# A change to a kernel

A Trainium2 kernel in raw Bass. Each change is traced through the code before it is run; then its result is given, and at the end why.

## The inputs

From the reference program:

~~~python
D_MODEL = 1024
BATCH = 1
SEQ = 512
DEPTH = 2
DEC_BATCH = 1
DEC_SEQ = 32
PAST_LEN = 128
CHUNK = 64
Q_BLOCK = 128
N_A_LAYERS = DEPTH // 2
N_B_LAYERS = DEPTH - N_A_LAYERS
SB_HEAD_DIM = 64
SB_HEADS = D_MODEL // SB_HEAD_DIM
SB_WIDTH = SB_HEADS * SB_HEAD_DIM
MLA_NOPE = 128
MLA_ROPE = 64
MLA_V = 128
MLA_QK = MLA_NOPE + MLA_ROPE
MLA_HEADS = D_MODEL // MLA_V
MLA_WIDTH = MLA_HEADS * MLA_V
KV_LORA = D_MODEL // 2
Q_LORA = D_MODEL // 2
ROPE_THETA = 10000.0
EPS = 1e-6
NEG_BIG = -1e30
kernel_name = "sb_mla_yoco_stream_step"
_drawn_inputs = setup_inputs
def setup_inputs(seed: int = 0) -> dict:
    key = jax.random.key(seed)
    ks = iter(jax.random.split(key, 32))
    def nrm(shape, scale=1.0):
        return jax.random.normal(next(ks), shape, jnp.float32) * scale
    def gain(shape):
        return 1.0 + 0.1 * nrm(shape)
    d = D_MODEL
    return {
        "x_prompt": nrm((BATCH, SEQ, d)),
        "x_sample": nrm((DEC_BATCH, DEC_SEQ, d)),
        "cache_sb_k": nrm((N_A_LAYERS, DEC_BATCH, PAST_LEN, SB_HEADS, SB_HEAD_DIM)),
        "cache_sb_v": nrm((N_A_LAYERS, DEC_BATCH, PAST_LEN, SB_HEADS, SB_HEAD_DIM)),
        "cache_mla_latent": nrm((DEC_BATCH, PAST_LEN, KV_LORA)),
        "cache_mla_kpe": nrm((DEC_BATCH, PAST_LEN, MLA_ROPE)),
        "g_pre_a": gain((N_A_LAYERS, d)),
        "w_in_a": nrm((N_A_LAYERS, d, 4 * SB_WIDTH), d ** -0.5),
        "g_q_a": gain((N_A_LAYERS, SB_HEAD_DIM)),
        "g_k_a": gain((N_A_LAYERS, SB_HEAD_DIM)),
        "w_o_a": nrm((N_A_LAYERS, SB_WIDTH, d), SB_WIDTH ** -0.5),
        "g_kv": gain((d,)),
        "w_kv_a": nrm((d, KV_LORA + MLA_ROPE), d ** -0.5),
        "g_kv_a": gain((KV_LORA,)),
        "g_kpe": gain((MLA_ROPE,)),
        "w_kv_b": nrm((KV_LORA, MLA_HEADS * (MLA_NOPE + MLA_V)), KV_LORA ** -0.5),
        "g_knope": gain((MLA_NOPE,)),
        "g_pre_b": gain((N_B_LAYERS, d)),
        "w_in_b": nrm((N_B_LAYERS, d, Q_LORA + MLA_WIDTH), d ** -0.5),
        "g_qa": gain((N_B_LAYERS, Q_LORA)),
        "w_q_b": nrm((N_B_LAYERS, Q_LORA, MLA_HEADS * MLA_QK), Q_LORA ** -0.5),
        "g_qn": gain((N_B_LAYERS, MLA_NOPE)),
        "g_qp": gain((N_B_LAYERS, MLA_ROPE)),
        "w_o_b": nrm((N_B_LAYERS, MLA_WIDTH, d), MLA_WIDTH ** -0.5),
        "g_final": gain((d,)),
    }
def setup_inputs(seed=0):
    import zlib
    import numpy as np
    out = dict(_drawn_inputs(seed))
    spreads = {}
    factors = {'g_q_a': 3.416, 'g_knope': 8.0, 'g_pre_b': 5.516, 'g_qa': 8.0, 'g_qn': 8.0, 'g_qp': 8.0}
    for name, (base, spread) in spreads.items():
        noise = np.random.default_rng([zlib.crc32(name.encode()), seed]).standard_normal(out[name].shape)
        drawn = base * np.exp(spread * noise) if base else spread * noise
        out[name] = __import__('jax').numpy.asarray(drawn.astype(out[name].dtype))
    for name, factor in factors.items():
        out[name] = (out[name] * factor).astype(out[name].dtype)
    return out
~~~

## The kernel

This version passes the check below. Parts that the changes do not touch are left out, as marked.

~~~python
from contextlib import ExitStack
import numpy as np
import concourse.bass as bass
from concourse import mybir
F32 = mybir.dt.float32
F32R = mybir.dt.float32r
BF16 = mybir.dt.bfloat16
ALU = mybir.AluOpType
ACT = mybir.ActivationFunctionType
AX = mybir.AxisListType
P = 128
D = 1024
KD = D // P
SEQ, SMP, PAST = 512, 32, 128
NT = SEQ // P
TT = NT + 1
TOK = SEQ + SMP
HALF = TOK // 2
FLAT = KD * TOK + P - SMP
HD = 64
NP = D // P
# ... lines 22 to 25 left out
MP = NH // 2
# ... lines 27 to 34 left out
EPS = 1e-6
BIG = -1e30
G_OA, G_LAT, G_KPE, G_QA, G_GATE, G_D, G_OB = NP, NP + 2, NP + 3, NP + 4, NP + 5, NP + 7, NP + 7 + MP
LA = 320
LB = KV + ROPE - LA
PIECES = 4
COLS = {g: KD * 512 for g in range(G_OB + 2)}
COLS[G_LAT], COLS[G_KPE] = KD * LA, KD * LB
for _g in range(G_D, G_OB):
    COLS[_g] = KL * WD
UA = 1 + 2 * NT
UNIT_A = [None] + [(h, i) for i in reversed(range(NT)) for h in range(2)]
OA = 1 + NT
# ... lines 48 to 56 left out
DVE_A = [("C", 0), ("N", 0), ("C", 1), ("S", 0), ("N", 1), ("D", 0), ("O", 0), ("C", 2), ("W", 0), ("D", 1), ("C", 3),
         ("N", 2), ("M", 0), ("N", 3), ("O", 1), ("D", 2), ("D", 3), ("O", 2), ("G", 0), ("O", 3), ("W", 1), ("V", 0),
         ("W", 2), ("W", 3), ("G", 1), ("O", 4), ("H", 0)]
START_A = [("C", 0), ("N", 0), ("C", 1), ("N", 1), ("W", 0), ("X", 0), ("C", 2), ("N", 2), ("W", 1), ("X", 1), ("C", 3),
           ("N", 3), ("W", 2), ("M", 0), ("X", 2), ("G", 0), ("X", 3), ("W", 3), ("V", 0), ("X", 4), ("G", 1), ("Z", 0)]
# ... lines 62 to 74 stand in the diff
CD = len(CHUNKS)
CHUNK_D = {s: n for n, s in enumerate(CHUNKS)}
TURN = {"B": "Z", "Q": "X", "K": "Y"}
# ... lines 78 to 134 left out
def build(nc, a, out, scratch):
    x_p = a["x_prompt"][0].rearrange("(t p) d -> p t d", p=P)
    x_s = a["x_sample"][0]
# ... lines 138 to 151 left out
    with ExitStack() as ctx:
        base = (nc.sbuf_base + 63) // 64 * 64
# ... lines 154 to 165 left out
        def alias(name, shape, off, dt=F32):
            return place(name, shape, dt, off)
        ident = keep("ident", [P, P])
# ... lines 169 to 183 left out
        neg_half = keep("neg_half", [P, 4])
# ... lines 185 to 195 left out
        row_ss = keep("row_ss", [P, 3, TT])
        row_ms = keep("row_ms", [P, 3, TT])
        row_r = keep("row_r", [P, 3, TT])
        end_ms = keep("end_ms", [P, 8])
        half_ms, smp_ss, smp_ms, smp_r = end_ms[:, 0:NT], end_ms[:, 4:5], end_ms[:, 5:6], end_ms[:, 6:7]
# ... lines 201 to 203 left out
        raw = keep("raw", [P, KD * 512])
# ... lines 205 to 207 left out
        ht = [keep(f"ht{s}", [P, FLAT], F32R) for s in ("hi", "lo")]
# ... lines 209 to 214 stand in the diff
        vtok, o = alias("vtok", [P, 2, NT, P], o)
# ... lines 216 to 224 left out
        sgate, o = alias("sgate", [P, 2, TOK], o)
# ... lines 226 to 236 left out
        gated, o = alias("gated", [P, TOK], o)
        sq_s, o = alias("sq_s", [P, P], o)
        x2, o = alias("x2", [P, TT, D], o_s)
        xn, o = alias("xn", [P, TT, D], o)
        dump, _ = alias("dump", [P, D], o)
# ... lines 242 to 285 left out
        same = alias("same", [P, P], top - 512)[0]
        ys = alias("ys", [P, 2, P], top - 1536)[0]
        g_ys = alias("g_ys", [P, 2, P], top - 2560)[0]
        assert o_prob <= top - 2560
        bank = [ctx.enter_context(nc.psum_tensor(f"bank{b}", [P, 512], F32)) for b in range(8)]
        XTB = [(bank[4], bank[5]), (bank[2], bank[3])]
        LAB, QAB = [bank[2], bank[0], bank[1]], [bank[1], bank[0]]
        PRJ, SCR, TRB, OUT, XB = bank[0:2], bank[2:4], bank[4:6], bank[6], bank[7]
        def sem(name):
            return ctx.enter_context(nc.semaphore(name))
        s_hi = sem("s_hi")
        s_lo = sem("s_lo")
        s_raw = [sem(f"s_raw{j}") for j in range(PIECES)]
# ... lines 299 to 309 left out
        s_glo = sem("s_glo")
        s_x2d = [sem(f"s_x2d{i}") for i in range(TT)]
        s_rows_g = sem("s_rows_g")
        s_x2sum = sem("s_x2sum")
        s_x2out = sem("s_x2out")
        s_ct = sem("s_ct")
        s_latc = sem("s_latc")
        s_latn = sem("s_latn")
# ... lines 318 to 332 left out
        s_stay = sem("s_stay")
# ... lines 334 to 337 left out
        s_odone = sem("s_odone")
        s_gcol = sem("s_gcol")
        s_xn = sem("s_xn")
# ... lines 341 to 351 left out
        s_ghi = sem("s_ghi")
        s_zeros_b = sem("s_zeros_b")
        s_yprod = sem("s_yprod")
        s_ct_lo = sem("s_ct_lo")
        s_ct_hi = sem("s_ct_hi")
# ... lines 357 to 362 stand in the diff
        s_lata = sem("s_lata")
# ... lines 364 to 381 left out
        s_row_ss = sem("s_row_ss")
# ... lines 383 to 393 left out
        s_same = sem("s_same")
        s_ys_d = sem("s_ys_d")
# ... lines 396 to 404 left out
        s_row_ms = sem("s_row_ms")
        s_row_r = sem("s_row_r")
# ... lines 407 to 418 left out
        def raw_count(g):
            return 32 * (g + 1)
# ... lines 421 to 423 left out
        def acol(t, k, tile, width=TOK):
            return t[:, k * width + tile * P:k * width + tile * P + P]
        def row_tiles(g, j, slot, cols):
            m, n = gain_row(g)
# ... lines 428 to 433 stand in the diff
            return qn2[:, sl, 2 * NOPE:QR].rearrange("p (h s d) -> p h s d", h=2, s=2)[:, :, s, :]
        def three(eng, dst, pairs, ready=None):
            n = len(pairs)
            for k, (st, mv) in enumerate(pairs):
# ... lines 438 to 445 left out
        def _(sp):
            def load_group(g, piece, js=range(PIECES)):
                for j in js:
                    if not isinstance(g, int) or g:
                        known = isinstance(g, int)
                        split = j + 1
                        if known:
                            split = max(split, min(PIECES, -(-(j + 1) * COLS[g] // COLS[g - 1])))
                        sp.wait_ge(s_hi, PIECES * (g - 1) + split)
# ... lines 455 to 460 stand in the diff
                v = raw[:, :].rearrange("p (k f c) -> p k f c", k=KD, f=4)
                load_group(g, lambda j: [(v[:, k, :, :], w_in[:, k, :, bass.ds(g * P, P)])
                                         for k in (2 * j, 2 * j + 1)], js)
            def load_cols(g, w, c0, n, js=range(PIECES)):
# ... lines 465 to 553 left out
            sp.wait_ge(s_glo, NP)
            sp.wait_ge(s_kout, 16 * NP)
# ... lines 556 to 562 stand in the diff
                             (sin_t[:, :, :], a["rope_sin"].rearrange("(t p) d -> p t d", p=P))]:
                sp.dma_start(dst, src).then_inc(s_rope_d, 16)
            sp.dma_start(g_lat[:, :], a["g_kv_a"].rearrange("(a n) -> a n", a=1).to_broadcast([P, KV])).then_inc(s_rows_g, 16)
# ... lines 566 to 577 stand in the diff
            load_late(G_QA)
            for i, t in enumerate(ORDER):
                n = P if t < NT else SMP
                sp.wait_ge(s_latn, i + 1)
# ... lines 582 to 589 left out
            sp.dma_start(g_fin[:, :], a["g_final"].rearrange("(a n) -> a n", a=1).to_broadcast([P, D])).then_inc(s_gfin, 16)
            g_by_group = a["g_final"].rearrange("(a h j c) -> a h j c", a=1, h=2, j=4)
# ... lines 592 to 599 stand in the diff
            sp.wait_ge(s_latout, 32 * TT)
            for t in range(NT):
                sp.dma_start(x2e[:, t, :], scratch[t * P:(t + 1) * P, :]).then_inc(s_x2in[t], 16)
            y_by_group = y_s[0].rearrange("t (h j c) -> t h j c", h=2, j=4)
            sp.wait_ge(s_ys_n, 1)
            for j in range(4):
                sp.dma_start(y_by_group[:, :, j, :], ys[j * SMP:(j + 1) * SMP, :, :]).then_inc(s_yout, 16)
# ... lines 607 to 613 left out
        def _(pe):
            def weights(g):
                pe.wait_ge(s_hi, PIECES * (g + 1))
                pe.wait_ge(s_lo, PIECES * (g + 1))
            def piece(g, kn=KD):
                def ready(k):
                    if k * PIECES % kn == 0:
                        pe.wait_ge(s_hi, PIECES * g + k * PIECES // kn + 1)
                        pe.wait_ge(s_lo, PIECES * g + k * PIECES // kn + 1)
                return ready
            def sample_k(k):
                for j in range(3):
                    mm = pe.matmul(XB[j * SMP:(j + 1) * SMP, 0:P], hs[:, k, :],
                                   raw[:, k * 512 + j * P:k * 512 + (j + 1) * P], start=(k == 0), stop=(k == KD - 1),
                                   skip_group_check=True)
# ... lines 629 to 713 left out
            def out_a(p, par, o):
# ... lines 715 to 730 left out
                for j in range(i + 1):
                    for h in range(2):
                        r = slice(h * HD, (h + 1) * HD)
                        mm = pe.matmul(OUT[r, i * P:(i + 1) * P], vtok[:, par, j, r], wt[:, i % 2, j, h, :],
# ... lines 735 to 758 stand in the diff
                            proj_a(q, qpar, n)
                            if not att and n + 3 < NT:
                                turn_x(n + 3)
                        elif what == "M" and not (isinstance(q, int) and q + 1 >= NP):
# ... lines 763 to 778 left out
            def turn_x(t):
# ... lines 780 to 782 left out
                for j in range(2):
                    if begun(2 * (i - 2) + j + 1):
                        pe.wait_ge(s_xt_lo, 2 * (i - 2) + j + 1)
                    for k in range(KD // 2):
                        K = j * KD // 2 + k
# ... lines 788 to 806 left out
            pe.wait_ge(s_dve_c, CA * NP)
            pe.wait_ge(s_xev, XA * NP)
            step_a(7, 1, ahead=False)
            def residual(n, ks=range(KD)):
                for k in ks:
                    mm = residual_k(n, k)
# ... lines 813 to 850 stand in the diff
                    ([acol(ht[m], k, ORDER[i]) for m in range(2)], [wcol(G_LAT, m, k, 0, LA, LA) for m in range(2)])
                    for k in range(KD)], piece(G_LAT) if i == 0 else None).then_inc(s_lata, 1)
            def lat_b(i):
                if begun(i - 1):
                    pe.wait_ge(s_latn, i - 1)
                if i == 1:
                    pe.wait_ge(s_ct_lo, 2 * (TT - 1))
# ... lines 858 to 860 left out
            def lat_turn(i):
# ... lines 862 to 868 left out
                if i < TT:
                    pe.wait_ge(s_latn, i + 1)
# ... lines 871 to 873 left out
                for k in range(KL):
# ... lines 875 to 883 stand in the diff
            lat_b(2)
            pe.wait_ge(s_ct_lo, 2 * TT)
# ... lines 886 to 1107 left out
            for t in range(NT):
# ... lines 1109 to 1111 left out
                mm.then_inc(s_yprod, 1)
                if t == 0:
                    pe.wait_ge(s_same, 8)
                    pe.wait_ge(s_ys_ss, 1)
                    pe.matmul(XB[:, 2 * P:2 * P + 1], same[:, :], smp_ss[:, :], start=True,
                              stop=True).then_inc(s_ys_fold, 1)
        def last_reader(g):
# ... lines 1119 to 1125 stand in the diff
                return s_latm, TT
            if g == G_GATE + 1:
                return s_latm, 2 * TT
            return s_proj, CA * NP + NH * (g - G_D + 1)
        def last_reader_d(h):
            if isinstance(h, int) and h < 0:
# ... lines 1132 to 1138 stand in the diff
            return t[:, j * KD // 2 * TOK:(j + 1) * KD // 2 * TOK].rearrange(
# ... lines 1140 to 1145 stand in the diff
                n = cols // PIECES
                act.wait_ge(s_raw[j], raw_count(g))
                if gain_row(g):
                    for hi, _, w, scale in row_tiles(g, j, slot, cols):
                        last = nc.scalar.activation(hi, w, ACT.Copy, scale=scale)
                    last.then_inc(s_hi, 1)
                    return
                c = slice(j * n, (j + 1) * n)
                nc.scalar.activation(whi[slot][:, c], raw[:, c], ACT.Copy).then_inc(s_hi, 1)
            def split_group(g):
                if g > 1:
                    sem, n = last_reader(g)
                    act.wait_ge(sem, n)
                for j in range(PIECES):
                    split_piece(g, j, g % 2, COLS[g])
            def square_x(t):
# ... lines 1162 to 1165 left out
                nc.scalar.activation(dump_x[0:n, :], x_in[0:n, t, :], ACT.Square,
                                     accum_out=row_ss[0:n, 0, t:t + 1]).then_inc(s_row_ss, 1)
# ... lines 1168 to 1236 left out
            def stay_a(p, par, u):
# ... lines 1238 to 1242 left out
                nc.scalar.activation(stay[0:r, ub, SEQ - n:SEQ], SCR[ub][0:r, 0:n], ACT.Sigmoid,
                                     scale=-1.0).then_inc(s_stay, 1)
            def wtev_a(p, par, u):
                ub = (par + u) % 2
                act.wait_ge(s_tr, UA * p + u + 1)
                if u == 0:
                    if begun(OA * (p - 1) + 1):
                        act.wait_ge(s_av, OA * (p - 1) + 1)
                    nc.scalar.activation(wts[:, :, :],
                                         TRB[ub][:, 0:2 * P].rearrange("p (j c) -> p j c", j=2)[:, :, 0:2 * SMP],
                                         ACT.Copy).then_inc(s_wtev, 1)
# ... lines 1254 to 1259 left out
                nc.scalar.activation(wt[:, i % 2, 0:i + 1, h, :],
                                     TRB[ub][:, 0:(i + 1) * P].rearrange("p (j c) -> p j c", j=i + 1),
# ... lines 1262 to 1268 stand in the diff
                        q, qpar = p + 1, 1 - par
# ... lines 1270 to 1304 left out
            step_a(6, 0)
# ... lines 1306 to 1342 stand in the diff
                if t != NT:
                    nc.scalar.activation(turned(latt[0], lat_slot(t), P), bank[4][:, :].rearrange("p (k c) -> p k c", k=KL),
                                         ACT.Copy).then_inc(s_lat_hi, 1)
# ... lines 1346 to 1349 left out
                nc.scalar.activation(dst, bank[5][:, 0:n], ACT.Copy).then_inc(s_kpet_e, 1)
            def qa_hi(t):
                n = P
                act.wait_ge(s_latx, LT + t + 1)
                nc.scalar.activation(turned(qat[0], t, n, width=SEQ),
                                     bank[4][:, :].rearrange("p (k c) -> p k c", k=KL)[:, :, 0:n],
                                     ACT.Copy).then_inc(s_lat_hi, 1)
# ... lines 1357 to 1361 left out
            def square_b(i):
                act.wait_ge(s_latm, i + 1)
                b = bank[3 + 3 * (i % 2)]
# ... lines 1365 to 1371 stand in the diff
            lat_hi(0)
            square_a(3)
            split_late(G_QA, 0)
# ... lines 1375 to 1384 left out
            for t in range(TT):
                act.wait_ge(s_latm, TT + t + 1)
                act.wait_ge(s_lat_ss, TT + t)
                nc.scalar.activation(sqc[:, :], QAB[t % 2][:, :], ACT.Square,
                                     accum_out=lat_ss[:, TT + t, 0:1]).then_inc(s_lat_ss, 1)
# ... lines 1390 to 1531 left out
        def _(pool):
            def split_piece(g, j, slot, cols):
                n = cols // PIECES
                c = slice(j * n, (j + 1) * n)
                pool.wait_ge(s_hi, PIECES * g + j + 1)
                nc.gpsimd.tensor_tensor(wlo[slot][:, c], raw[:, c], whi[slot][:, c].bitcast(F32),
                                        ALU.subtract).then_inc(s_lo, 1)
            def split_group(g):
                if g > 1:
                    sem, n = last_reader(g)
                    pool.wait_ge(sem, n)
                for j in range(PIECES):
                    split_piece(g, j, g % 2, COLS[g])
# ... lines 1545 to 1573 left out
            nc.gpsimd.affine_select(out=seen[:, SEQ - P:SEQ], in_=seen[:, SEQ - P:SEQ], compare_op=ALU.is_gt, fill=1.0,
                                    base=0, pattern=[[-1, P]], channel_multiplier=1).then_inc(s_masks, 1)
            for h in range(2):
                r = slice(h * SMP, (h + 1) * SMP)
                pool.wait_ge(s_masks, 4 + h)
                nc.gpsimd.affine_select(out=seen_s[r, PAST:SKEY], in_=seen_s[r, PAST:SKEY], compare_op=ALU.is_gt,
                                        fill=1.0, base=0, pattern=[[-1, SMP]],
                                        channel_multiplier=1).then_inc(s_masks, 1)
# ... lines 1582 to 1590 left out
            def sample_r(g):
                r = slice(0, 2 * SMP)
                pool.wait_ge(s_smp_ms, g + 1)
                nc.gpsimd.tensor_tensor(rstd_s[r, :], msq_s[r, :], neg_half[r, 0:2], ALU.pow).then_inc(s_smp_r, 1)
            def step_a(p, par, att=True, ahead=True):
                for what, n in DVE_A if att else START_A:
# ... lines 1597 to 1600 left out
                    elif what == "M" and ahead and not (isinstance(p, int) and p + 2 >= NP):
                        sample_r(p + 2)
# ... lines 1603 to 1617 stand in the diff
                if n < TT:
                    nc.gpsimd.tensor_tensor(lat_ss[:, n, 0:1], lat_ss[:, n, 0:1], lat_ss[:, n, 2:3],
                                            ALU.add).then_inc(s_lat_sum, 1)
                    pool.wait_ge(s_lat_sum, n + 1)
                nc.gpsimd.tensor_scalar(lat_ms[:, n, 0:1], lat_ss[:, n, 0:1], 1.0 / KV, EPS,
                                        ALU.mult, ALU.add).then_inc(s_lat_ms, 1)
# ... lines 1624 to 1649 left out
            def rope_lo(q, t):
                pool.wait_ge(s_qhi, NT * q + t + 1)
                nc.gpsimd.tensor_tensor(rope_part(t % 2, 1), pe_tmp2[:, 0, :].rearrange("p (h d) -> p h d", h=2),
                                        rope_part(t % 2, 0), ALU.subtract).then_inc(s_qlo, 1)
# ... lines 1654 to 1658 left out
                        rope_lo(p + 1, CHUNKS[n][1])
# ... lines 1660 to 1671 stand in the diff
                                        ALU.add).then_inc(s_half_ms, 1)
            def second_half(t):
                pool.wait_ge(s_half_ss, NT + t + 1)
                pool.wait_ge(s_half_ms, NT + t)
                nc.gpsimd.tensor_scalar(row_ms[:, 2, t:t + 1], row_ss[:, 2, t:t + 1], 1.0 / D, half_ms[:, t:t + 1],
                                        ALU.mult, ALU.add).then_inc(s_half_ms, 1)
                pool.wait_ge(s_half_ms, NT + t + 1)
                nc.gpsimd.tensor_tensor(row_r[:, 2, t:t + 1], row_ms[:, 2, t:t + 1], neg_half[:, 0:1],
                                        ALU.pow).then_inc(s_row_r, 1)
# ... lines 1681 to 1688 left out
        def _(dve):
# ... lines 1690 to 1707 left out
            def split_piece(g, j, slot, cols):
                n = cols // PIECES
                c = slice(j * n, (j + 1) * n)
                dve.wait_ge(s_hi, PIECES * g + j + 1)
                if gain_row(g):
                    for hi, lo, w, scale in row_tiles(g, j, slot, cols):
                        last = v.scalar_tensor_tensor(out=lo, in0=w, scalar=scale, in1=hi.bitcast(F32), op0=ALU.mult,
                                                      op1=ALU.subtract)
                    last.then_inc(s_lo, 1)
                    return
                v.tensor_tensor(wlo[slot][:, c], raw[:, c], whi[slot][:, c].bitcast(F32),
                                ALU.subtract).then_inc(s_lo, 1)
            def split_late(g, j):
                if j == 0:
                    sem, n = last_reader(g)
                    dve.wait_ge(sem, n)
                split_piece(g, j, g % 2, COLS[g])
# ... lines 1725 to 1741 left out
            v.tensor_scalar(g_s[0:SMP, :, :], g_s[0:SMP, :, :], HD ** -0.5, None, ALU.mult).then_inc(s_gscale, 1)
# ... lines 1743 to 1749 stand in the diff
                dve.wait_ge(s_sqd, NT * q + c + 1)
                if begun(NT * q + c - 1):
                    dve.wait_ge(s_rs, NT * q + c - 1)
                v.tensor_reduce(ssq[:, sl, :], sq[:, :].rearrange("p (a d) -> p a d", a=4), AX.X,
                                ALU.add).then_inc(s_msq_d, 1)
                dve.wait_ge(s_msq_d, NT * q + c + 1)
                v.tensor_scalar(msq[:, sl, :], ssq[:, sl, :], 1.0 / HD, EPS, ALU.mult, ALU.add).then_inc(s_mean, 1)
# ... lines 1757 to 1796 left out
            def weight_a(p, par, u):
# ... lines 1798 to 1804 left out
                dve.wait_ge(s_left, UA * p + u + 1)
                if begun(UA * p + u - 1):
                    dve.wait_ge(s_tr, UA * p + u - 1)
                v.tensor_tensor(wgt[0:r, ub, 0:n], left[0:r, ub, SEQ - n + 1:SEQ + 1], left[0:r, ub, SEQ - n:SEQ],
                                ALU.subtract).then_inc(s_wgt, 1)
            def gate_out(p, par, o):
                dve.wait_ge(s_av, OA * p + o + 1)
                if o == 0:
                    if begun(p):
# ... lines 1814 to 1823 stand in the diff
                        if not att and n + 3 < NT:
# ... lines 1825 to 1857 left out
                step_a(2 * i + 2, 0)
# ... lines 1859 to 1887 stand in the diff
            def rotary_norm(src, r, gain):
# ... lines 1889 to 1917 left out
            def qa_lo(t):
# ... lines 1919 to 1925 left out
                v.tensor_tensor(turned(qat[1], t, n, width=SEQ),
                                bank[4][:, :].rearrange("p (k c) -> p k c", k=KL)[:, :, 0:n],
# ... lines 1928 to 1934 stand in the diff
                dve.wait_ge(s_lat_r, i + 1)
# ... lines 1936 to 1938 left out
                v.scalar_tensor_tensor(out=lat[:, t, LA:KV], in0=b[:, 0:KV - LA], scalar=lat_r[:, i, 0:1],
                                       in1=g_lat[:, LA:KV], op0=ALU.mult, op1=ALU.mult).then_inc(s_latn, 1)
# ... lines 1941 to 2128 left out
            dve.wait_ge(s_lo, PIECES * (G_D + 1))
# ... lines 2130 to 2132 left out
            gated_lo(KD - 1)
            for j in range(1, PIECES):
# ... lines 2135 to 2141 stand in the diff
                for nh in range(2):
                    c = slice(nh * 512, (nh + 1) * 512)
                    v.scalar_tensor_tensor(out=x2e[:, t, c], in0=x2e[:, t, c], scalar=row_r[:, 2, t:t + 1],
                                           in1=g_fin[:, c], op0=ALU.mult, op1=ALU.mult).then_inc(s_yn, 1)
            def add_sample(nh):
# ... lines 2147 to 2153 stand in the diff
                add_y(t, 0)
# ... lines 2155 to 2157 left out
            v.tensor_scalar(smp_ms[:, :], XB[:, 2 * P:2 * P + 1], 1.0 / D, EPS, ALU.mult, ALU.add).then_inc(s_ys_ms, 1)
# ... lines 2159 to 2172 left out
def kernel(**inputs):
# ... lines 2174 to 2181 left out
    scratch = nc.dram_tensor("x2_scratch", (TT * P, D), F32, kind="Internal").ap()
# ... lines 2183 to 2185 left out
~~~

## The check

Each version is built for the chip and then run in the instruction-level simulator with its race detector on. The run must end, and the outputs must be finite and agree with the reference within bounds. A version can fail by a data race, a semaphore race, a deadlock, NaN or inf, wrong values, a read of memory that it has not written, or a refusal by the build. The simulator fills memory that was never written with NaN and refuses most reads of bytes that still belong to an earlier tile.

## Change 1, to the kernel above

~~~diff
--- before.py
+++ after.py
@@ -62,13 +62,13 @@
 PE_Z = [("S", 0), ("D", 0), ("R", 0), ("D", 1), ("T", 0), ("R", 1), ("T", 1), ("O", 0), ("R", 2), ("T", 2), ("D", 2),
         ("R", 3), ("O", 1), ("T", 3), ("R", 4), ("T", 4), ("D", 3), ("R", 5), ("O", 2), ("T", 5), ("R", 6), ("T", 6),
         ("R", 7), ("O", 3), ("R", 8), ("T", 7), ("R", 9), ("T", 8), ("R", 10), ("O", 4)]
-PE_Z += [("R", r) for r in range(11, 3 * (KD - 1))]
+PE_Z += [("J", 0)] + [("R", r) for r in range(11, 3 * (KD - 1))]
 ACT_Z = [("S", 0), ("D", 0), ("T", 0), ("D", 1), ("T", 1), ("T", 2), ("D", 2), ("T", 3), ("T", 4), ("D", 3), ("T", 5),
-         ("T", 6), ("T", 7), ("T", 8), ("H", 0), ("W", 0), ("W", 1), ("W", 2), ("W", 3)]
+         ("T", 6), ("T", 7), ("T", 8), ("H", 0), ("W", 0), ("W", 1)]
 DVE_Z = [("S", 0), ("D", 0), ("D", 1), ("O", 0), ("D", 2), ("O", 1), ("D", 3), ("O", 2), ("O", 3), ("O", 4), ("H", 0),
-         ("W", 0), ("W", 1), ("W", 2), ("W", 3)]
-RES_BANK = [3, 0, 1, 7, 2, 3, 0, 2, 0, 1]
-RES_FREE = {TT: 1, TT + 1: 2, TT + 2: 5, TT + 3: 7, TT + 4: 3}
+         ("W", 0), ("W", 1)]
+RES_BANK = [0, 1, 7, 3, 0, 1, 3, 1]
+RES_FREE = {NT: 1, NT + 1: 2, NT + 2: 4, NT + 3: 6}
 ORDER = [NT] + list(range(NT))
 UNIT_D = [None] + [(h, i) for h in range(2) for i in reversed(range(NT))]
 CHUNKS = [("B", NT)] + [(w, t) for t in range(NT) for w in "QK"] + [("K", TT)]
@@ -209,6 +209,7 @@
         o_gt = at[0]
         gt = [keep(f"gt{s}", [P, FLAT], F32R) for s in ("hi", "lo")]
         o_s = at[0]
+        gt_f = alias("gt_f", [P, KD * TOK], o_gt)[0]
         x_in, _ = alias("x_in", [P, TT, D], o_gt)
         qkt, o = alias("qkt", [P, 2, 2, SEQ], o_s)
         qs, o = alias("qs", [P, 2, 2 * SMP], o)
@@ -357,6 +358,9 @@
         s_lat_lo = sem("s_lat_lo")
         s_kpet_e = sem("s_kpet_e")
         s_krl = sem("s_krl")
+        s_res_smp = sem("s_res_smp")
+        s_x2smp = sem("s_x2smp")
+        s_x2fold = sem("s_x2fold")
         s_qhi = sem("s_qhi")
         s_qlo = sem("s_qlo")
         s_latx = sem("s_latx")
@@ -428,6 +432,9 @@
             for K in range(j * KD // PIECES, (j + 1) * KD // PIECES):
                 c = slice(K * n, (K + 1) * n)
                 yield whi[slot][:, c], wlo[slot][:, c], raw[:, c], g_col[:, m, K:K + 1]
+        def sample_gated(k):
+            c = k * TOK + SEQ
+            return gt_f[:, bass.ds(c, SMP)]
         def lat_slot(t):
             return min(t, NT)
         def rope_part(sl, s):
@@ -455,6 +462,8 @@
                         sp.wait_ge(s_lo, PIECES * (g - 1) + split)
                         if not known or g <= NP:
                             sp.wait_ge(s_smp, PIECES * (g - 1) + split)
+                        if known and G_OA < g <= G_LAT:
+                            sp.wait_ge(s_res_smp, g - G_OA)
                     for dst, src in piece(j):
                         sp.dma_start(dst, src).then_inc(s_raw[j], 16)
             def load_pair(g, js=range(PIECES)):
@@ -556,7 +565,9 @@
             for i in range(2):
                 sp.wait_ge(s_vout[i], 8 * NP)
                 sp.wait_ge(s_sout[i], 16 * NP)
-            sp.dma_start(x2[0:SMP, NT, :], x_s).then_inc(s_x2d[NT], 16)
+            x_by_group = x_s.rearrange("t (h j c) -> t h j c", h=2, j=4)
+            for j in range(4):
+                sp.dma_start(ys[j * SMP:(j + 1) * SMP, :, :], x_by_group[:, :, j, :]).then_inc(s_x2d[NT], 16)
             for t in range(NT):
                 sp.dma_start(x2[:, t, :], x_p[:, t, :]).then_inc(s_x2d[t], 16)
             for dst, src in [(cos_t[:, :, :], a["rope_cos"].rearrange("(t p) d -> p t d", p=P)),
@@ -566,12 +577,11 @@
             sp.dma_start(g_qar[:, :], a["g_qa"].to_broadcast([P, KV])).then_inc(s_rows_g, 16)
             load_late(G_LAT)
             load_late(G_KPE)
-            for i, t in enumerate(ORDER):
-                n = P if t < NT else SMP
-                sp.wait_ge(s_x2sum, TT + i + 1)
-                sp.dma_start(scratch[t * P:t * P + n, :], x2[0:n, t, :]).then_inc(s_x2out, 16)
+            for t in range(NT):
+                sp.wait_ge(s_x2sum, NT + t + 1)
+                sp.dma_start(scratch[t * P:(t + 1) * P, :], x2[:, t, :]).then_inc(s_x2out, 16)
             sp.wait_ge(s_ct, 2 * TT)
-            sp.wait_ge(s_x2out, 16 * TT)
+            sp.wait_ge(s_x2out, 16 * NT)
             sp.dma_start(lat[:, TT, :], a["cache_mla_latent"][0]).then_inc(s_latc, 16)
             for h in range(2):
                 sp.dma_start(kpe[:, TT, h * ROPE:(h + 1) * ROPE], a["cache_mla_kpe"][0]).then_inc(s_latc, 16)
@@ -592,8 +602,6 @@
             for j in range(4):
                 r = slice(j * SMP, (j + 1) * SMP)
                 sp.dma_start(g_ys[r, :, :], g_by_group[:, :, j, :].to_broadcast([SMP, 2, P])).then_inc(s_ys_d, 16)
-                sp.dma_start(ys[r, :, :], scratch[SEQ:TOK, :].rearrange("t (h j c) -> t h j c", h=2, j=4)[:, :, j, :]
-                             ).then_inc(s_ys_d, 16)
             sp.wait_ge(s_ys_prod, 1)
             load_late(G_OB + 1)
             sp.wait_ge(s_score2, UA * MP)
@@ -735,24 +743,38 @@
                                        start=(j == 0), stop=(j == i))
                 mm.then_inc(s_av, 1)
             def residual_k(n, k):
-                i, nh = n % TT, n // TT
-                st = [acol(gt[m], k, ORDER[i]) for m in range(2)]
+                t, nh = n % NT, n // NT
+                st = [acol(gt[m], k, t) for m in range(2)]
                 mv = [wcol(G_OA + nh, m, k, 0, 512, 512) for m in range(2)]
                 b = bank[RES_BANK[n]][:, :]
                 pe.matmul(b, st[0], mv[0], start=(k == 0), stop=False)
                 pe.matmul(b, st[0], mv[1], start=False, stop=False)
                 return pe.matmul(b, st[1], mv[0], start=False, stop=(k == KD - 1))
             def early_k(r):
-                n, k = 1 + r // (KD - 1), r % (KD - 1)
-                if n == 1:
+                n, k = r // (KD - 1), r % (KD - 1)
+                if n == 0:
                     piece(G_OA)(k)
                     pe.wait_ge(s_ghi, k + 1)
                     pe.wait_ge(s_glo, k + 1)
                 residual_k(n, k)
+            def residual_sample(nh):
+                if nh == 0:
+                    pe.wait_ge(s_odone, OA * (NP - 1) + 1)
+                    pe.wait_ge(s_stay, UA * NP)
+                for k in range(KD):
+                    if k % 2 == 0:
+                        pe.wait_ge(s_raw[k // 2], raw_count(G_OA + nh))
+                    for j in range(4):
+                        mm = pe.matmul(bank[2][j * SMP:(j + 1) * SMP, nh * P:(nh + 1) * P], sample_gated(k),
+                                       raw[:, k * 512 + j * P:k * 512 + (j + 1) * P], start=(k == 0), stop=(k == KD - 1),
+                                       skip_group_check=True)
+                mm.then_inc(s_res_smp, 1)
             def step_a(p, par, att=True, ahead=True):
                 for what, n in START_A if not att else PE_A if ahead else PE_Z:
                     if what == "R":
                         early_k(n)
+                    elif what == "J":
+                        residual_sample(0)
                     elif what in AHEAD:
                         q, qpar = p + 1, 1 - par
                         if what == "C":
@@ -813,38 +835,50 @@
                 mm.then_inc(s_yprod, 1)
             def turn_x2(i):
                 t = ORDER[i]
-                n = P if t < NT else SMP
                 pe.wait_ge(s_xn, TT + i + 1)
                 for j in range(2):
                     if begun(2 * (i - 2) + j + 1):
                         pe.wait_ge(s_ct_lo, 2 * (i - 2) + j + 1)
+                    b = bank[4 + 2 * (i % 2) + j]
+                    if t == NT:
+                        pe.transpose(b[:, 0:P], xn[:, NT, j * P:(j + 1) * P], ident[:, :]).then_inc(s_ct, 1)
+                        continue
                     for k in range(KD // 2):
                         K = j * KD // 2 + k
-                        mm = pe.transpose(bank[4 + 2 * (i % 2) + j][:, k * P:k * P + n],
-                                          xn[0:n, t, K * P:(K + 1) * P], ident[0:n, 0:n])
+                        mm = pe.transpose(b[:, k * P:(k + 1) * P], xn[:, t, K * P:(K + 1) * P], ident[:, :])
                     mm.then_inc(s_ct, 1)
             pe.wait_ge(s_stay, UA * NP)
             for k in range(KD - 2):
-                residual_k(0, k)
-            pe.wait_ge(s_zeros_b, 2)
+                residual_k(NT - 1, k)
             pe.wait_ge(s_ghi, NP)
             pe.wait_ge(s_glo, NP)
-            residual(0, range(KD - 2, KD))
-            for n in range(1, TT - 1):
+            for n in range(NT - 1):
                 residual(n, [KD - 1])
-            residual(TT - 1)
-            weights(G_OA + 1)
-            for i in range(TT):
-                pe.wait_ge(s_x2sum, RES_FREE[TT + i])
-                residual(TT + i)
-                if i:
-                    turn_x2(i - 1)
+            residual(NT - 1, range(KD - 2, KD))
+            residual_sample(1)
+            for t in range(NT):
+                n = NT + t
+                pe.wait_ge(s_x2sum, RES_FREE[n])
+                for k in range(KD):
+                    if t == 0:
+                        piece(G_OA + 1)(k)
+                    mm = residual_k(n, k)
+                mm.then_inc(s_yprod, 1)
+                if t == 0:
+                    pe.wait_ge(s_same, 8)
+                    pe.wait_ge(s_row_ss, TT + 1)
+                    pe.matmul(bank[2][:, 2 * P:2 * P + 1], same[:, :], smp_ss[:, :], start=True,
+                              stop=True).then_inc(s_x2fold, 1)
+                else:
+                    turn_x2(t - 1)
             def lat_a(i):
                 ready = 2 * max(2, i + 1)
                 pe.wait_ge(s_ct_hi, ready)
                 pe.wait_ge(s_ct_lo, ready)
-                if i < 3:
-                    pe.wait_ge(s_x2sum, 2 * TT - 2 + i)
+                if i == 0:
+                    pe.wait_ge(s_row_ms, TT + 1)
+                elif i < 3:
+                    pe.wait_ge(s_x2sum, NT + 1 if i == 1 else 2 * NT)
                 else:
                     pe.wait_ge(s_latn, i - 2)
                 three(pe, LAB[i % 3][:, 0:LA], [
@@ -875,9 +909,11 @@
                     pe.transpose(bank[4][:, k * P:(k + 1) * P], lat[:, t, k * P:(k + 1) * P], ident[:, :])
                 pe.transpose(bank[5][:, 0:P], kpe[:, t, :], ident[:, :]).then_inc(s_latx, 1)
             lat_a(0)
+            turn_x2(TT - 2)
             lat_a(1)
             turn_x2(TT - 1)
             lat_a(2)
+            pe.wait_ge(s_x2sum, 2 * NT)
             lat_b(0)
             lat_b(1)
             lat_a(3)
@@ -1119,7 +1155,7 @@
             if not isinstance(g, int) or g < G_LAT:
                 return s_proj, CA * (g - 1)
             if g <= G_KPE:
-                return s_yprod, TT * (1 + g - G_LAT)
+                return s_yprod, NT * (1 + g - G_LAT)
             if g == G_QA:
                 return s_lata, TT
             if g <= G_GATE:
@@ -1132,7 +1168,7 @@
                 return last_reader(G_D + 1)
             return s_proj2, CD * (h + 1)
         def gt_pair(t, p):
-            return t[:, bass.ds(p * TOK, TOK)]
+            return t[:, bass.ds(p * TOK, SEQ)]
         def turned(t, tile, n, k=KL, width=LS * P):
             return t[:, 0:k * width].rearrange("p (k c) -> p k c", k=k)[:, :, tile * P:tile * P + n]
         def half_turned(t, j, tile, n):
@@ -1140,6 +1176,10 @@
                 "p (k c) -> p k c", k=KD // 2)[:, :, tile * P:tile * P + n]
         def blocks(b, n):
             return b[:, :].rearrange("p (k c) -> p k c", k=KD // 2)[:, :, 0:n]
+        def turned_x2(i):
+            for j in range(2):
+                b = bank[4 + 2 * (i % 2) + j]
+                yield j, b[:, 0:P].rearrange("p (k c) -> p k c", k=KD // 2) if i == 0 else blocks(b, P)
         @block.scalar
         def _(act):
             def split_piece(g, j, slot, cols):
@@ -1262,7 +1302,7 @@
                                      ACT.Copy).then_inc(s_wtev, 1)
             def out_hi(p):
                 act.wait_ge(s_odone, OA * (p + 1))
-                nc.scalar.activation(gt_pair(gt[0], p), gated[:, :], ACT.Copy).then_inc(s_ghi, 1)
+                nc.scalar.activation(gt_pair(gt[0], p), gated[:, 0:SEQ], ACT.Copy).then_inc(s_ghi, 1)
             def step_a(p, par, att=True, ahead=True):
                 for what, n in START_A if not att else ACT_A if ahead else ACT_Z:
                     if what in AHEAD:
@@ -1306,37 +1346,45 @@
             step_a(7, 1, ahead=False)
             def square_x2(i):
                 t = ORDER[i]
-                n = P if t < NT else SMP
-                act.wait_ge(s_x2sum, TT + i + 1)
                 act.wait_ge(s_row_ss, TT + i)
-                nc.scalar.activation(dump[0:n, :], x2[0:n, t, :], ACT.Square,
-                                     accum_out=row_ss[0:n, 1, i:i + 1]).then_inc(s_row_ss, 1)
+                if t == NT:
+                    act.wait_ge(s_x2smp, 1)
+                    nc.scalar.activation(dump[:, 0:2 * P], ys[:, :, :].rearrange("p h c -> p (h c)"), ACT.Square,
+                                         accum_out=smp_ss[:, :]).then_inc(s_row_ss, 1)
+                    return
+                act.wait_ge(s_x2sum, NT + t + 1)
+                nc.scalar.activation(dump[:, :], x2[:, t, :], ACT.Square,
+                                     accum_out=row_ss[:, 1, i:i + 1]).then_inc(s_row_ss, 1)
             def norm_x2(i):
                 t = ORDER[i]
-                n = P if t < NT else SMP
                 act.wait_ge(s_row_r, TT + i + 1)
-                nc.scalar.activation(xn[0:n, t, :], x2[0:n, t, :], ACT.Copy,
-                                     scale=row_r[0:n, 1, i:i + 1]).then_inc(s_xn, 1)
+                if t == NT:
+                    nc.scalar.activation(xn[:, NT, 0:2 * P], ys[:, :, :].rearrange("p h c -> p (h c)"), ACT.Copy,
+                                         scale=smp_r[:, :]).then_inc(s_xn, 1)
+                    return
+                nc.scalar.activation(xn[:, t, :], x2[:, t, :], ACT.Copy, scale=row_r[:, 1, i:i + 1]).then_inc(s_xn, 1)
             def x2_hi(i):
                 t = ORDER[i]
                 n = P if t < NT else SMP
-                for j in range(2):
+                for j, b in turned_x2(i):
                     act.wait_ge(s_ct, 2 * i + j + 1)
-                    nc.scalar.activation(half_turned(ht[0], j, t, n), blocks(bank[4 + 2 * (i % 2) + j], n),
-                                         ACT.Copy).then_inc(s_ct_hi, 1)
-            split_group(G_LAT)
+                    nc.scalar.activation(half_turned(ht[0], j, t, n), b, ACT.Copy).then_inc(s_ct_hi, 1)
+            def split_late(g, j):
+                if j == 0:
+                    sem, n = last_reader(g)
+                    act.wait_ge(sem, n)
+                split_piece(g, j, g % 2, COLS[g])
+            for j in (2, 3):
+                split_piece(G_OA + 1, j, (G_OA + 1) % 2, COLS[G_OA + 1])
             for i in range(TT):
                 square_x2(i)
                 if i:
                     x2_hi(i - 1)
                 norm_x2(i)
+                if i < PIECES:
+                    split_late(G_LAT, i)
             split_group(G_KPE)
             x2_hi(TT - 1)
-            def split_late(g, j):
-                if j == 0:
-                    sem, n = last_reader(g)
-                    act.wait_ge(sem, n)
-                split_piece(g, j, g % 2, COLS[g])
             def lat_hi(i):
                 t = ORDER[i] if i < TT else TT
                 act.wait_ge(s_latx, i + 1)
@@ -1365,7 +1413,7 @@
                 nc.scalar.activation(sqc[:, LA:KV], b[:, 0:KV - LA], ACT.Square, accum_out=lat_ss[:, i, 2:3])
                 nc.scalar.activation(sq_pe[:, :], b[:, KV - LA:LB], ACT.Square,
                                      accum_out=lat_ss[:, i, 1:2]).then_inc(s_lat_ss, 1)
-            act.wait_ge(s_x2out, 16 * TT)
+            act.wait_ge(s_x2out, 16 * NT)
             for i in range(3):
                 square_a(i)
                 square_b(i)
@@ -1603,15 +1651,21 @@
             step_a(-1, 1, att=False)
             step_a(0, 0)
             pool.wait_ge(s_xt, 2 * TT)
-            nc.gpsimd.memset(gt[0][:, KD * TOK:FLAT].bitcast(F32), 0.0).then_inc(s_zeros_b, 1)
-            nc.gpsimd.memset(gt[1][:, KD * TOK:FLAT].bitcast(F32), 0.0).then_inc(s_zeros_b, 1)
             with pool.Fori(0, 2) as i:
                 step_a(2 * i + 1, 1)
                 step_a(2 * i + 2, 0)
             step_a(5, 1)
             step_a(6, 0)
             step_a(7, 1, ahead=False)
-            for i in range(TT):
+            pool.wait_ge(s_glo, NP)
+            nc.gpsimd.memset(same[:, :], 0.0).then_inc(s_same, 1)
+            for i in range(7):
+                pool.wait_ge(s_same, i + 1)
+                nc.gpsimd.affine_select(out=same[:, :], in_=same[:, :], compare_op=ALU.not_equal, fill=1.0,
+                                        base=(i - 3) * SMP, pattern=[[-1, P]], channel_multiplier=1).then_inc(s_same, 1)
+            pool.wait_ge(s_row_ms, TT + 1)
+            nc.gpsimd.tensor_tensor(smp_r[:, :], smp_ms[:, :], neg_half[:, 0:1], ALU.pow).then_inc(s_row_r, 1)
+            for i in range(1, TT):
                 rms_rows(1, i)
             def rms_lat(n):
                 pool.wait_ge(s_lat_ss, n + 1)
@@ -1660,12 +1714,6 @@
             step_d(-1, 1)
             for p in range(MP):
                 step_d(p, p % 2, ahead=p + 1 < MP)
-            pool.wait_ge(s_latn, 2 * TT)
-            nc.gpsimd.memset(same[:, :], 0.0).then_inc(s_same, 1)
-            for i in range(7):
-                pool.wait_ge(s_same, i + 1)
-                nc.gpsimd.affine_select(out=same[:, :], in_=same[:, :], compare_op=ALU.not_equal, fill=1.0,
-                                        base=(i - 3) * SMP, pattern=[[-1, P]], channel_multiplier=1).then_inc(s_same, 1)
             def first_half(t):
                 pool.wait_ge(s_half_ss, t + 1)
                 nc.gpsimd.tensor_scalar(half_ms[:, t:t + 1], row_ss[:, 1, t:t + 1], 1.0 / D, EPS, ALU.mult,
@@ -1743,7 +1791,7 @@
             dve.wait_ge(s_gscale, 4)
             def out_lo(p):
                 dve.wait_ge(s_ghi, p + 1)
-                v.tensor_tensor(gt_pair(gt[1], p), gated[:, :], gt_pair(gt[0], p).bitcast(F32),
+                v.tensor_tensor(gt_pair(gt[1], p), gated[:, 0:SEQ], gt_pair(gt[0], p).bitcast(F32),
                                 ALU.subtract).then_inc(s_glo, 1)
             def sums_a(q, par, c):
                 sl = c % 2
@@ -1814,10 +1862,12 @@
                         dve.wait_ge(s_ghi, p)
                     if begun(p):
                         dve.wait_ge(s_glo, p)
-                c0, n = (SEQ, SMP) if o == 0 else ((NT - o) * P, P)
-                b0 = 0 if o == 0 else c0
-                v.tensor_tensor(gated[:, c0:c0 + n], OUT[:, b0:b0 + n], sgate[:, par, c0:c0 + n],
-                                ALU.mult).then_inc(s_odone, 1)
+                if o == 0:
+                    v.tensor_tensor(sample_gated(p), OUT[:, 0:SMP], sgate[:, par, SEQ:TOK],
+                                    ALU.mult).then_inc(s_odone, 1)
+                    return
+                c = slice((NT - o) * P, (NT - o + 1) * P)
+                v.tensor_tensor(gated[:, c], OUT[:, c], sgate[:, par, c], ALU.mult).then_inc(s_odone, 1)
             def step_a(p, par, att=True, ahead=True):
                 for what, n in START_A if not att else DVE_A if ahead else DVE_Z:
                     if what == "C" and ahead:
@@ -1859,29 +1909,38 @@
             step_a(5, 1)
             step_a(6, 0)
             step_a(7, 1, ahead=False)
-            def add_x(i, nh):
-                t = ORDER[i]
-                n = P if t < NT else SMP
+            def add_x(t, nh):
                 c = slice(nh * 512, (nh + 1) * 512)
-                m = TT * nh + i
-                dve.wait_ge(s_x2d[t], 16)
-                dve.wait_ge(s_yprod, m + 1)
-                v.tensor_tensor(x2[0:n, t, c], bank[RES_BANK[m]][0:n, :], x2[0:n, t, c], ALU.add).then_inc(s_x2sum, 1)
+                n = NT * nh + t
+                if nh == 0:
+                    dve.wait_ge(s_x2d[t], 16)
+                dve.wait_ge(s_yprod, n + 1)
+                v.tensor_tensor(x2[:, t, c], bank[RES_BANK[n]][:, :], x2[:, t, c], ALU.add).then_inc(s_x2sum, 1)
             def x2_lo(i):
                 t = ORDER[i]
                 n = P if t < NT else SMP
-                for j in range(2):
+                for j, b in turned_x2(i):
                     dve.wait_ge(s_ct_hi, 2 * i + j + 1)
-                    v.tensor_tensor(half_turned(ht[1], j, t, n), blocks(bank[4 + 2 * (i % 2) + j], n),
-                                    half_turned(ht[0], j, t, n).bitcast(F32), ALU.subtract).then_inc(s_ct_lo, 1)
-            for i in range(TT):
-                add_x(i, 0)
-            for i in range(TT):
-                add_x(i, 1)
-                if i:
-                    x2_lo(i - 1)
-                if i < PIECES:
-                    split_late(G_LAT, i)
+                    v.tensor_tensor(half_turned(ht[1], j, t, n), b, half_turned(ht[0], j, t, n).bitcast(F32),
+                                    ALU.subtract).then_inc(s_ct_lo, 1)
+            for t in range(NT):
+                add_x(t, 0)
+            for j in (2, 3):
+                split_piece(G_OA + 1, j, (G_OA + 1) % 2, COLS[G_OA + 1])
+            dve.wait_ge(s_x2d[NT], 16 * 4)
+            dve.wait_ge(s_res_smp, 2)
+            v.tensor_tensor(ys[:, :, :], bank[2][:, 0:2 * P].rearrange("p (h c) -> p h c", h=2), ys[:, :, :],
+                            ALU.add).then_inc(s_x2smp, 1)
+            for t in range(NT):
+                add_x(t, 1)
+                if t == 0:
+                    dve.wait_ge(s_x2fold, 1)
+                    v.tensor_scalar(smp_ms[:, :], bank[2][:, 2 * P:2 * P + 1], 1.0 / D, EPS, ALU.mult,
+                                    ALU.add).then_inc(s_row_ms, 1)
+                else:
+                    x2_lo(t - 1)
+                split_late(G_LAT, t)
+            x2_lo(TT - 2)
             x2_lo(TT - 1)
             for j in range(PIECES):
                 split_late(G_KPE, j)
@@ -1928,7 +1987,7 @@
                                 turned(qat[0], t, n, width=SEQ).bitcast(F32), ALU.subtract).then_inc(s_lat_lo, 1)
             dve.wait_ge(s_rows_g, 32)
             dve.wait_ge(s_rope_d, 32)
-            dve.wait_ge(s_x2out, 16 * TT)
+            dve.wait_ge(s_x2out, 16 * NT)
             def lat_norm(i):
                 t = ORDER[i]
                 b = bank[3 + 3 * (i % 2)]
@@ -2135,7 +2194,7 @@
                 split_piece(G_OB + 1, j, (G_OB + 1) % 2, COLS[G_OB + 1])
             def add_y(t, nh):
                 c = slice(nh * 512, (nh + 1) * 512)
-                dve.wait_ge(s_yprod, 2 * TT + NT * nh + t + 1)
+                dve.wait_ge(s_yprod, 2 * NT + NT * nh + t + 1)
                 v.tensor_tensor(x2e[:, t, c], bank[t][:, :], x2e[:, t, c], ALU.add).then_inc(s_ysum, 1)
             def norm_y(t):
                 dve.wait_ge(s_row_r, 2 * TT + t + 1)
@@ -2147,7 +2206,7 @@
                 dve.wait_ge(s_ys_prod, nh + 1)
                 v.tensor_tensor(ys[:, nh, :], XB[:, nh * P:(nh + 1) * P], ys[:, nh, :], ALU.add).then_inc(s_ys_sum, 1)
             dve.wait_ge(s_gfin, 16)
-            dve.wait_ge(s_ys_d, 16 * 8)
+            dve.wait_ge(s_ys_d, 16 * 4)
             add_sample(0)
             for t in range(NT):
                 dve.wait_ge(s_x2in[t], 16)
~~~

### Trace

1. Hunks in order.
- Schedules: `("J", 0)` enters `PE_Z`; ACT and DVE lose W2/W3; `RES_BANK` and `RES_FREE` are rewritten for 2·NT = 8 products.
- `gt_f`: an F32 alias over `gt[0]`. New semaphores `s_res_smp`, `s_x2smp`, `s_x2fold`. New helper `sample_gated`.
- SP: loads 9 and 10 wait on `s_res_smp`; the sample x goes to `ys` in four DMAs; `x2out` shrinks to NT; the `ys` reload from scratch goes.
- PE: `residual_k`, `early_k`, `residual_sample`, `turn_x2`, the residual loop, and the waits of `lat_a`.
- ACT: `gt_pair` narrows to SEQ; `square_x2`, `norm_x2`, `x2_hi` and the split order change.
- Pool: the zero memsets go; `same` is built early; `smp_r` is made there.
- DVE: `gate_out`, `add_x`, the `ys` sum, `smp_ms`, and two count changes.

2. Gated sample bytes. `sample_gated(k)` covers words k·544+512 to k·544+543 of `gt[0]`. `gt_pair` writes only words p·544 to p·544+511, and `acol(gt, k, t)` with t ≤ 3 ends at k·544+512. The two sets are disjoint, so the plain F32 bytes never enter an F32R product. The removed pad at `KD * TOK` was reached only by tile NT, which `residual_k` no longer uses. The removed `s_zeros_b` wait goes with it.

3. Does the p = 0 write hit a live `x_in`, which shares `o_gt`? `gate_out` begins with `dve.wait_ge(s_av, OA * p + o + 1)`. That increment comes from PE after its start-up transposes, and matmuls complete in program order on TensorE. The normalisation reads of `x_in` precede those transposes.

4. Product of J. Output `bank[2][j*32:(j+1)*32, nh*128:+128]` has stationary `[128, 32]` and moving `raw[:, k*512 + j*P: +128]`. Column nh·512 + j·128 + c lands at quadrant j, matching `"t (h j c) -> t h j c"` in the x load. Start partitions are 0/32/64/96, which are legal column tiles. The zero region in the Trainium skill's PSUM page is bank × quadrant. The nh = 0 group has finished before nh = 1 starts; a later `start` clears bits, not data, so columns 0–127 survive. The fold at column 256 starts only after both groups.

5. Is `raw` stable during J? Piece k//2 holds k and k+1, with `raw_count` 32·(g+1). Load 9 requires `s_res_smp` ≥ 1 and load 10 ≥ 2, each after the last matmul reading that group. J needs `s_odone` 5·7+1 = 36 and `s_stay` 9·8 = 72; both follow O0 and units already issued in `PE_Z`. SCR[0] is bank 2, so the `s_stay` wait also frees the bank. SP's order around load 9 is left out; no cycle is visible in what is printed.

6. First-half residuals. r = 0..20 gives n = 0, 1, 2 in banks 0, 1, 7 with k = 0..6. n = 3 uses bank 3, k = 0..5, then 6..7 after `s_ghi`/`s_glo` reach 8. `s_yprod` rises 1, 2, 3, 4 in the order `add_x` expects.

7. Second half: n = 4 bank 0 needs x2sum 1; n = 5 bank 1 needs 2; n = 6 bank 3 needs 4; n = 7 bank 1 again needs 6, the sum of n = 5. All match DVE order. `turn_x2(1)` takes banks 6 and 7 after x2sum 4, so bank 7's n = 2 read (3) is done. `lat_a(0)` uses bank 2 after `s_row_ms` 6, which follows DVE's read of the fold. `lat_a(1)` uses bank 0 after x2sum 5, and `lat_a(2)` bank 1 after 8. `lat_b(0)` on bank 3 follows the added wait for 8, and bank 6 in `lat_b(1)` keeps `s_ct_lo` 8.

8. Cycle through the sample norm? ACT splits pieces 2, 3 of group 9 and waits `s_x2smp`. DVE sums n = 0..3, does the lo pieces, waits `s_x2d[NT]` 64 and `s_res_smp` 2, then adds `ys`. PE's `residual_sample(1)` needs only raw 9. ACT then raises `s_row_ss` to 6. PE finishes n = 4, waits `s_same` 8 (1 memset + 7 selects) and folds; DVE makes `smp_ms`, Pool `smp_r`, ACT `norm_x2(0)`. Every arrow points forward.

9. Middle trip, t = 2: DVE add n = 6, then `x2_lo(1)` needs `s_ct_hi` 4. ACT at i = 2 squares on x2sum 6, and `x2_hi(1)` needs PE's `turn_x2(1)`, issued after n = 6 and needing only `s_xn` 7. Last: `x2_hi(3)` at i = 4 needs `turn_x2(3)`, which sits behind `lat_a(0)`; that needs ct counts of 4 and all of `G_LAT`, whose piece 3 ACT splits at i = 3. DVE's `x2_lo(4)` precedes its KPE lo split, while ACT reaches `x2_hi(4)` after `split_group(G_KPE)`, which does not need DVE's lo. No loop results.

10. Mixed increments. `s_row_ms` goes from 5 to 6 by DVE; Pool waits for 6 before its own i = 1, so no other increment can meet that wait. `s_row_r` stays with Pool and ends at 10, matching `2 * TT + t + 1`. `s_yprod` ends the stage at 8, matching `2 * NT` in `add_y` and `NT * (1 + g - G_LAT)`.

11. Sample transpose. `xn[:, NT, j*P:(j+1)*P]` is 128 × 128, with rows jq·32+t. Its transpose has free index jq·32+t, viewed as `[P, 4, 32]`, and K = 4·j + jq matches `half_turned`. The fold matrix joins rows equal modulo 32, so `1.0 / D` covers all 1024 columns.

12. Lifetimes. `ys` and `same` sit at `top - 1536` and `top - 512`, and now live from this stage to the end. Phase D is covered by `assert o_prob <= top - 2560`. The removed `pool.wait_ge(s_latn, 2 * TT)` raises the question whether latent-stage buffers share those bytes. Those placements (lines 242 to 285) and the size of the earlier layout are left out, so no overlap can be shown. On entry, the `ys` DMA follows `s_glo`, `s_kout`, `s_vout` and `s_sout`; `same` follows `s_glo` alone.

13. ACT's early writes to `dump` and `xn` follow `s_x2smp`, hence `s_x2d[NT]`, hence SP's waits on the phase-A outputs. `s_ys_d` falls to 64 with four DMAs left. Operands are legal: Pool touches SBUF only, and DVE's `ys` sum takes one PSUM input.

14. Weighing: banks, counts and orders all close on printed lines. The riskiest new access is the long residence of `ys` and `same` at the top of memory, closed for phase D by the assert and open only in unseen placements. The forecast is a pass, with a race or corrupted values there as the main alternative.

Verdict before the run: it passes the check (chance of passing: 70 in 100).

### Result

The version passed the check. It also gave the right result on a Trainium2 chip.

## Why change 1 passed

A near version deadlocked:

~~~text
DeadlockException: Deadlock detected!
simulate(): machine quiescent with 53 timeline(s) still parked — deadlock:
  core 0 I-10026: parked on SemWait { wait: SyncWait { sync_type: semaphore, id: 177, ant_name: Some("s_yprod"), wait_mode: sem_ge_imm, wait_value: Some(14), wait_reg: None }, receive_overhead_ns: 7 }
  core 0 I-5667: parked on SemWait { wait: SyncWait { sync_type: semaphore, id: 224, ant_name: Some("s_ys_ss"), wait_mode: sem_ge_imm, wait_value: Some(1), wait_reg: None }, receive_overhead_ns: 29 }
[cut]
~~~

From that version to this one:

~~~diff
--- before.py
+++ after.py
@@ -2195,5 +2195,5 @@
             def add_y(t, nh):
                 c = slice(nh * 512, (nh + 1) * 512)
-                dve.wait_ge(s_yprod, 2 * TT + NT * nh + t + 1)
+                dve.wait_ge(s_yprod, 2 * NT + NT * nh + t + 1)
                 v.tensor_tensor(x2e[:, t, c], bank[t][:, :], x2e[:, t, c], ALU.add).then_inc(s_ysum, 1)
             def norm_y(t):
~~~

The break that the near version shows is the base of the last `s_yprod` waits. Change 1 cuts the residual products from 2·TT = 10 to 2·NT = 8, so the final stage starts from 8. `dve.wait_ge(s_yprod, 2 * NT + NT * nh + t + 1)` then asks for 9 to 16, which are the final products.

The near version keeps `2 * TT`. Its first-half waits are 11, 12, 13, 14. The message shows a wait for 14 parked, which is t = 3, nh = 0. PE has 8 + 4 first-half products; its loop with `mm.then_inc(s_yprod, 1)` adds one at t = 0, making 13, then parks at `pe.wait_ge(s_ys_ss, 1)`, the second parked wait. The fourteenth increment comes only after that wait.

Likely `s_ys_ss` needs the sample sum that DVE makes after the wait on which it is stuck; those lines are left out, and the message names no pair. The deciding rule comes from the code's counts: a wait value must be reached by increments that do not themselves depend on what the waiter does after that wait.

The trace in hindsight. The forecast was right. One count in step 1 is false: it gives DVE "two count changes", but the diff changes three there, the `s_x2out` wait, the base in `add_y` and the `s_ys_d` wait. The forecast does not rest on it; Step 10 decided it: "`s_yprod` ends the stage at 8, matching `2 * NT`". Recounted: four increments in each half, so 8. It did not follow a wrong base to the deadlock.

Step 3 relies on the start-up order of the `x_in` reads, step 5 on SP's order around load 9, and step 12 on placements; those lines are left out. The result settles the open doubt in step 12 as far as the run goes: the simulator reported no race on `ys` or `same`, and the chip run gave the right result.

To carry over. When a change alters how many increments an early stage puts on a semaphore that a later stage also counts, recompute the base of every later wait. A base too high by two can let several waits through and park only where the producer itself waits on that consumer.
